# A change to a kernel

A Trainium2 kernel in raw Bass. Each change is traced through the code before it is run; then its result is given, and at the end why.

## The inputs

From the reference program:

~~~python
D_MODEL = 1024
BATCH = 1
SEQ = 512
DEPTH = 2
CHUNK = 64
D_MIX = D_MODEL
D_CONV = D_MIX // 2
D_POOL = D_MIX - D_CONV
CONV_HEADS = 8
CONV_WIDTH = 31
POOL_WINDOWS = (2, 4, 8, 16)
N_POOL_GROUPS = len(POOL_WINDOWS)
POOL_GROUP = D_POOL // N_POOL_GROUPS
D_IN = 2 * D_CONV + D_POOL
PEER_HEADS = 8
N_KEYS = 128
N_EXPERTS = N_KEYS * N_KEYS
D_KEY = 256
D_HALF = D_KEY // 2
PEER_TOPK = 16
PEER_BLOCK = 128
EPS = 1e-6
kernel_name = "hybrid_conv_pool_peer_encoder"
_drawn_inputs = setup_inputs
def setup_inputs(seed: int = 0) -> dict:
    key = jax.random.key(seed)
    ks = jax.random.split(key, 24)
    f32 = jnp.float32
    D = D_MODEL
    def nrm(k, shape, scale):
        return jax.random.normal(k, shape, f32) * scale
    return {
        "x": nrm(ks[0], (BATCH, SEQ, D), 1.0),
        "c": nrm(ks[1], (BATCH, D), 1.0),
        "w_ada": nrm(ks[2], (DEPTH, D, 6 * D), 0.5 * D ** -0.5),
        "b_ada": nrm(ks[3], (DEPTH, 6 * D), 0.02),
        "norm1_g": 1.0 + nrm(ks[4], (DEPTH, D), 0.05),
        "norm2_g": 1.0 + nrm(ks[5], (DEPTH, D), 0.05),
        "w_in": nrm(ks[6], (DEPTH, D, D_IN), D ** -0.5),
        "w_out": nrm(ks[7], (DEPTH, D_MIX, D), D_MIX ** -0.5),
        "conv_w": nrm(ks[8], (DEPTH, CONV_WIDTH, D_CONV), CONV_WIDTH ** -0.5),
        "conv_b": nrm(ks[9], (DEPTH, D_CONV), 0.02),
        "conv_ln_g": 1.0 + nrm(ks[10], (DEPTH, D_CONV), 0.05),
        "conv_ln_b": nrm(ks[11], (DEPTH, D_CONV), 0.02),
        "pool_w": nrm(ks[12], (DEPTH, N_POOL_GROUPS, POOL_GROUP, POOL_GROUP), POOL_GROUP ** -0.5),
        "pool_b": nrm(ks[13], (DEPTH, N_POOL_GROUPS, POOL_GROUP), 0.02),
        "pool_scale": 1.0 + nrm(ks[14], (DEPTH, D_POOL), 0.1),
        "peer_wq": nrm(ks[15], (DEPTH, D, PEER_HEADS * D_KEY), D ** -0.5),
        "peer_keys": nrm(ks[16], (DEPTH, PEER_HEADS, 2, N_KEYS, D_HALF), D_HALF ** -0.5),
        "peer_u": nrm(ks[17], (DEPTH, N_EXPERTS, D), D ** -0.5),
        "peer_v": nrm(ks[18], (DEPTH, N_EXPERTS, D), (PEER_HEADS * PEER_TOPK) ** -0.5),
        "final_g": 1.0 + nrm(ks[19], (D,), 0.05),
    }
def setup_inputs(seed=0):
    import zlib
    import numpy as np
    out = dict(_drawn_inputs(seed))
    spreads = {}
    factors = {'norm1_g': 3.355,
     'norm2_g': 8.0,
     'conv_b': 8.0,
     'conv_ln_g': 5.498,
     'conv_ln_b': 8.0,
     'pool_b': 8.0,
     'peer_wq': 2.858,
     'peer_keys': 2.828,
     'peer_u': 3.158,
     'peer_v': 2.842}
    for name, (base, spread) in spreads.items():
        noise = np.random.default_rng([zlib.crc32(name.encode()), seed]).standard_normal(out[name].shape)
        drawn = base * np.exp(spread * noise) if base else spread * noise
        out[name] = __import__('jax').numpy.asarray(drawn.astype(out[name].dtype))
    for name, factor in factors.items():
        out[name] = (out[name] * factor).astype(out[name].dtype)
    return out
~~~

## The kernel

This version passes the check below. Parts that the changes do not touch are left out, as marked.

~~~python
from contextlib import ExitStack
import concourse.bass as bass
from concourse import mybir
ALU = mybir.AluOpType
ACT = mybir.ActivationFunctionType
AX_X = mybir.AxisListType.X
F32 = mybir.dt.float32
F32R = mybir.dt.float32r
F16 = mybir.dt.float16
U32 = mybir.dt.uint32
I32 = mybir.dt.int32
P = 128
LOWEST = -3.4028234e38
GATE_UP = 16384.0
COL_NORM1, COL_NORM2, COL_BADA = 0, 8, 16
COL_CONVB, COL_LNG, COL_LNB, COL_POOLB, COL_POOLS, COL_CONVW = 64, 68, 72, 76, 80, 84
def hybrid_encoder(nc, x_in, c_in, ada_t, win_t, wout_t, wq_t, u_t, v_t, keys_in, poolw_in, small_in,
                   finalg_in, ident_in, out):
    DEPTH, N_ADA = ada_t.shape[0], ada_t.shape[1]
    D = ada_t.shape[3]
    KC = D // P
    LAST = DEPTH - 1
    T = x_in.shape[2]
    N_WIN, N_WOUT, N_WQ, N_U, N_V = (w.shape[1] for w in (win_t, wout_t, wq_t, u_t, v_t))
    CONV = N_WIN // 3
    TAPS = 31
    WINDOWS = (2, 4, 8, 16)
    HEADS, TOPK = N_WQ // 2, 16
    SEGS = 2 * HEADS
    TT = T // P
    EPS = 1e-6
    RING = 4
    SHARED = 4
    PE_TAPS = TAPS + SHARED
    OWN_LOW = N_WIN + 2
    SUM_LAG = 3
    ADDED = 5
    TAPS_PER_LOW = 6
    GATED_AT = {18: 1, 34: 2, 50: 3}
    BEGUN = 2
    EARLY_LATER = 4
    LATER_SLOTS = 4
    UPAD, ZPAD = TAPS - 1, max(WINDOWS)
# ... lines 44 to 56 left out
    RETRIEVING = 14 * N_U // 32
    EXTRA = 16
    TG = T - P
    TD = TG - EXTRA
    PICKS = HEADS * TOPK
# ... lines 62 to 64 left out
    ROWS = 4
    EARLY_ROWS = 12
    FETCHED = TURNS - EARLY_ROWS
    TOK = 8
    GTOK = 64
    GBLOCKS = TG // GTOK
    EARLY, LATE = RETRIEVING + 2 * RING, TG // TOK
    G_OF = [(GBLOCKS + 1) // 2, GBLOCKS // 2]
    EARLY_FROM = 12
    FULL_FROM = EARLY_FROM + EARLY_ROWS
    CELLS_AHEAD = 5
    assert ROWS == RING and EARLY_ROWS <= N_U - EARLY - LATE
# ... lines 77 to 82 stand in the diff
    with ctx:
        def sb(name, shape, dt=F32):
            return ctx.enter_context(nc.sbuf_tensor(name, shape, dt))
        def sem(name):
            return ctx.enter_context(nc.semaphore(name))
        x = sb("x", [P, KC, T])
        h = sb("h", [P, KC, T])
        h_hi = sb("h_hi", [P, KC, T], F32R)
        h_lo = sb("h_lo", [P, KC, T], F32R)
# ... lines 92 to 94 left out
        v_hi = sb("v_hi", [P, 2, T], F32R)
        v_lo = sb("v_lo", [P, 2, T], F32R)
        norm_tmp = sb("norm_tmp", [P, 4, T])
        scratch = sb("scratch", [P, 32 * T])
        u_pad = sb("u_pad", [P, CONV, UPAD + T])
        z_pad = sb("z_pad", [P, CONV, ZPAD + T])
        keys = sb("keys", [P, SEGS * P])
        small = sb("small", [P, COL_CONVW + CONV * TAPS])
        ones = sb("ones", [P, P])
        ident = sb("ident", [P, P])
        iota_b = sb("iota_b", [P, P], F16)
        iota_f = sb("iota_f", [P, 16])
# ... lines 107 to 116 left out
        def part(at, n):
            return scratch[:, at * T:(at + n) * T]
        mix = part(0, 8).rearrange("p (c t) -> p c t", t=T)
        sq = part(8, 8).rearrange("p (c t) -> p c t", t=T)
        conv_y = part(16, 4).rearrange("p (c t) -> p c t", t=T)
        pooled = part(20, 4).rearrange("p (c t) -> p c t", t=T)
        psum_a = part(24, 3)[:, 0:2 * (ZPAD + T)].rearrange("p (c t) -> p c t", t=ZPAD + T)
        conv_odd = part(27, 1)
        sig = part(28, 2).rearrange("p (c t) -> p c t", t=T)
        poolw = part(30, 1).rearrange("p (g d) -> p g d", d=P)
        iota_i = part(31, 1)[:, 0:P].bitcast(I32)
        def tap(i):
            return part(8 + i // TT, 1)[:, i % TT * P:(i % TT + 1) * P] if i < TAPS else \
                part(31, 1)[:, (i - TAPS) * P:(i - TAPS + 1) * P]
        ada = part(16, 8).rearrange("p (s c) -> p s c", c=D)
        q_t = part(0, 16).rearrange("p (n t) -> p n t", t=T)
        ada_next = part(0, 2 * NEXT_SLOTS).rearrange("p (s c) -> p s c", c=D)
        scores = part(16, 16).rearrange("p (a s k) -> p a s k", a=TT, s=SEGS)
        g_out = part(0, 32).rearrange("p (b i t) -> p b i t", b=2, t=GTOK)
        ga_in = part(0, RING)[:, 0:RING * TG].rearrange("p (s t) -> p s t", t=TG)
        g_in = part(RING, RING)[:, 0:RING * TG].rearrange("p (s b t) -> p s b t", s=2, b=GBLOCKS)
        own_x, own_y = part(26, 2), part(28, 2)
        v_rows = v_t.rearrange("l e p d -> (l e p) d")
        ga_cells = ga_dram.rearrange("e p t -> (e p t)").unsqueeze(1)
        u_flat, z_flat = (t[:, :, :].rearrange("p c t -> p (c t)") for t in (u_pad, z_pad))
        own_rows = [u_flat[:, 0:D], u_flat[:, D:2 * D], z_flat[:, 0:D], part(24, 2)]
# ... lines 143 to 149 stand in the diff
        early_rows = [hf[:, n * D:(n + 1) * D] for n in range(4)] + [part(8 + 2 * n, 2) for n in range(8)]
# ... lines 151 to 163 stand in the diff
        big2 = z_pad[:, :, :].rearrange("p c t -> p (c t)")[:, 0:SEGS * P]
        def later(n):
            s = n % LATER_SLOTS
            if EARLY_LATER <= n < 3 * KC:
# ... lines 168 to 175 stand in the diff
        x_landed, const_landed, cond_landed = sem("x_landed"), sem("const_landed"), sem("cond_landed")
        small_landed, poolw_landed, keys_landed = sem("small_landed"), sem("poolw_landed"), sem("keys_landed")
        consts_made, cond_ready = sem("consts_made"), sem("cond_ready")
        x_new = sem("x_new")
# ... lines 180 to 182 left out
        dve_step, act_step, pool_step = sem("dve_step"), sem("act_step"), sem("pool_step")
# ... lines 184 to 196 left out
        hi_ready_h, lo_ready_h = sem("hi_ready_h"), sem("lo_ready_h")
        q_ready, score_product, score_ready = sem("q_ready"), sem("score_product"), sem("score_ready")
        split_hi, chunk_done, gelu_done = sem("split_hi"), sem("chunk_done"), sem("gelu_done")
        ga_stored = [sem(f"ga_stored{s}") for s in range(RING)]
# ... lines 201 to 206 stand in the diff
        w_step, v_high, w_ready = sem("w_step"), sem("v_high"), sem("w_ready")
        own_ready, own_spread, early_landed = sem("own_ready"), sem("own_spread"), sem("early_landed")
        early_cells = [sem(f"early_cells{n}") for n in range(EARLY_ROWS // ROWS)]
        early_weighed, early_used = sem("early_weighed"), sem("early_used")
# ... lines 211 to 230 left out
        def _(sp):
            sp.dma_start(x[:, :, :], x_in).then_inc(x_landed, 16)
            sp.dma_start(cond[:, :], c_in.to_broadcast([P, D])).then_inc(cond_landed, 16)
# ... lines 234 to 245 left out
            with sp.Fori(0, DEPTH) as l:
# ... lines 247 to 286 left out
                with sp.If(l < LAST):
                    sp.wait_ge(score_ready, 4 * TT * l + 4 * TT)
# ... lines 289 to 292 left out
                    with sp.Fori(0, NEXT_ROUNDS // 2) as q:
                        for half in range(2):
                            for s in range(RING):
                                load_next(q + 1, RING * half + s)
                            up_round(2 * q + (NEXT_FROM + half))
# ... lines 298 to 300 left out
                def load_back(first, n):
# ... lines 302 to 307 left out
                    sp.dma_start(ga_in[:, slot, :], ga_dram[c][:, 0:TG]).then_inc(ga_landed[slot], 16)
# ... lines 309 to 329 left out
        def _(pe):
# ... lines 331 to 338 left out
            def sum_square(n_norm, k):
                pe.wait_ge(squared, KC * n_norm + (k + 1))
                mm = sums(sq, k, k, KC - 1)
                if k == KC - 1:
                    mm.then_inc(summed, 1)
            def spread_roots(n_root):
                pe.wait_ge(roots_made, n_root + 1)
                for a in range(TT):
                    root_a = norm_tmp[:, 1, 2 * TT + a:2 * TT + a + 1]
                    mm = pe.matmul(bank[:, 1, a * P:(a + 1) * P], root_a.to_broadcast([P, P]), ident[:, :],
                                   start=True, stop=True)
                mm.then_inc(spread, 1)
            def first_two(l, stage, order, h_base):
# ... lines 352 to 362 left out
                for n in range(2):
                    for i, k in enumerate(order):
                        if n == 0:
                            pe.wait_ge(lo_ready_h, 3 * KC * l + h_base + (i + 1))
                        mm = pe.matmul(bank[:, 2 + n, :], w_hi[:, n, k * P:(k + 1) * P], h_lo[:, k, :],
                                       start=False, stop=(i == KC - 1))
                    mm.then_inc(chunk_done, 1)
# ... lines 370 to 379 left out
            def other_half(l):
# ... lines 381 to 391 left out
                for n in range(2):
                    for k in range(CONV):
                        if n == 0:
                            pe.wait_ge(lo_ready_h, 3 * KC * l + KC + CONV + (k + 1))
                        mm = pe.matmul(bank[:, 2 + n, :], w_hi[:, n, k * P:(k + 1) * P], h_lo[:, k, :],
                                       start=False, stop=(k == CONV - 1))
                    mm.then_inc(chunk_done, 1)
            def product(l, first, n, to):
                b = n % 2
                wait_hi(pe, l, first, n)
                for k in range(KC):
                    for part_h in (h_hi, h_lo):
                        pe.matmul(to, w_hi[:, b, k * P:(k + 1) * P], part_h[:, k, :],
                                  start=(k == 0 and part_h is h_hi), stop=False)
                wait_lo(pe, l, first, n)
                for k in range(KC):
                    mm = pe.matmul(to, w_lo[:, b, k * P:(k + 1) * P], h_hi[:, k, :], start=False, stop=(k == KC - 1))
                mm.then_inc(chunk_done, 1)
            for k in range(KC):
                sum_square(0, k)
            with pe.Fori(0, DEPTH) as l:
# ... lines 413 to 421 left out
                for k in range(TAPS):
                    mm = pe.matmul(bank[:, 1, :], tap(k), u_pad[:, CONV - 1, k:k + T], start=(k == 0), stop=(k == TAPS - 1))
                mm.then_inc(conv_last, 1)
# ... lines 425 to 428 left out
                for i in range(SHARED):
                    k = TAPS - SHARED + i
                    mm = pe.matmul(bank[:, 2, :], tap(TAPS + i), u_pad[:, CONV - 2, k:k + T],
                                   start=(i == 0), stop=(i == SHARED - 1))
                mm.then_inc(conv_part, 1)
                for n, j in enumerate([0, 1, CONV - 1, CONV - 2]):
# ... lines 435 to 438 left out
                    mm = sums(conv_y, n, j, CONV - 1)
                mm.then_inc(ln_summed, 1)
                pool_half(l, 0)
                pe.wait_ge(centered, CONV * l + CONV)
                for j in range(CONV):
                    pe.wait_ge(ln_squared, CONV * l + (j + 1))
                    mm = sums(sq, j, j, CONV - 1)
                mm.then_inc(ln_summed, 1)
# ... lines 447 to 454 left out
                for n, k in enumerate([0] + list(range(ADDED + 1, KC))):
                    pe.wait_ge(squared, KC * (2 * l + 1) + (k + 1))
                    mm = sums(sq, n, k, KC - ADDED - 1)
                mm.then_inc(summed, 1)
# ... lines 459 to 466 left out
                for a in range(TT):
                    if a >= 2:
                        pe.wait_ge(score_ready, 4 * TT * l + 4 * (a - 1))
                    for s in range(SEGS):
                        mm = pe.matmul(bank[:, 4 * (a % 2) + s // 4, (s % 4) * P:(s % 4 + 1) * P],
                                       q_t[:, s, a * P:(a + 1) * P], keys_v[:, s, :], start=True, stop=True)
                        if s % 4 == 3:
                            mm.then_inc(score_product, 1)
# ... lines 475 to 477 left out
                pe.wait_ge(score_ready, 4 * TT * l + 4 * TT)
# ... lines 479 to 483 left out
                for n, src in enumerate((i1_f, i2_f, gate)):
                    for a in range(TT):
                        mm = pe.transpose(bank[:, 2 + n, a * P:(a + 1) * P], src[:, a, :], ident[:, :])
                mm.then_inc(turned, 1)
                for s in range(RING):
                    up_chunk(RETRIEVING // RING + 1, s)
                with pe.Fori(0, LATE // RING) as r:
                    for s in range(RING):
                        up_chunk(r + EARLY // RING, s)
                        b = s % 2
                        pe.wait_ge(hot_ready, LATE * l + RING * r + s + 1)
# ... lines 495 to 502 stand in the diff
                        up_chunk(r, s)
                def down_chunk(r, s, first=False):
                    b = s % 2
                    wait_hi(pe, l, r, stages["v"] + s)
# ... lines 507 to 514 left out
                    for k in range(KC):
                        mm = pe.matmul(bank[:, k, 0:TD], w_lo[:, b, k * P:(k + 1) * P], v_hi[:, b, 0:TD],
                                       start=False, stop=False)
                    mm.then_inc(chunk_done, 1)
                pe.wait_ge(gate_copied, LATE * l + LATE + 2)
# ... lines 520 to 532 left out
                for k in range(KC):
# ... lines 534 to 536 left out
                    pe.matmul(bank[:, k, TD:TG], own_x[:, k * P:(k + 1) * P], fold[:, :], start=True, stop=True)
                    pe.matmul(bank[:, k, TG:T], own_y[:, k * P:(k + 1) * P], ident[:, :], start=True, stop=True)\
# ... lines 539 to 546 left out
        def _(act):
            def copy(to, of):
                return act.activation(to, of, ACT.Copy)
# ... lines 550 to 558 left out
            def root(n_root):
                act.preload_act_table(ACT.Sqrt)
                act.wait_ge(var_ready, n_root + 1)
                act.activation(norm_tmp[:, 1, TT:2 * TT], norm_tmp[:, 1, 0:TT], ACT.Sqrt).then_inc(root_ready, 1)
# ... lines 563 to 565 left out
            with act.Fori(0, DEPTH) as l:
# ... lines 567 to 577 left out
                def shift_hi(n_norm, col):
                    for k in range(KC):
                        act.wait_ge(scaled, KC * n_norm + (k + 1))
                        act.activation(h_hi[:, k, :], h[:, k, :], ACT.Identity, bias=mod[:, col + k:col + k + 1])\
# ... lines 582 to 588 left out
                def begin_taps(j):
                    act.wait_ge(u_ready, CONV * l + (j + 1))
                    at = COL_CONVW + j * TAPS
                    act.activation(conv_y[:, j, :], u_pad[:, j, 0:T], ACT.Identity, scale=small[:, at:at + 1],
# ... lines 593 to 595 left out
                    act.activation(conv_y[:, CONV - 1, :] if j == 1 else conv_odd, u_pad[:, j, 1:1 + T], ACT.Copy,
                                   scale=small[:, at + 1:at + 2]).then_inc(taps_begun, 1)
                for n in range(N_WIN):
# ... lines 599 to 609 left out
                    for i in range(PE_TAPS * n // (N_WIN - 1), min(PE_TAPS * (n + 1) // (N_WIN - 1), PE_TAPS)):
                        j, k = (CONV - 1, i) if i < TAPS else (CONV - 2, i - SHARED)
                        at = COL_CONVW + j * TAPS + k
                        act.activation(tap(i), ident[:, :], ACT.Copy, scale=small[:, at:at + 1]).then_inc(taps_made, 1)
# ... lines 614 to 618 left out
                for g in range(CONV):
                    act.wait_ge(pool_product, CONV * l + (g + 1))
                    for to in (mix, h_hi):
                        ins = act.activation(to[:, CONV + g, :], bank[:, 4 + g, :], ACT.Identity, bias=pool_bias[:, g:g + 1],
                                             scale=small[:, COL_POOLS + g:COL_POOLS + g + 1])
                    ins.then_inc(hi_ready_h, 1)
# ... lines 625 to 653 left out
                for a in range(TT):
                    for b in range(4):
                        act.wait_ge(score_product, 4 * TT * l + (4 * a + b + 1))
                        copy(scores[:, a, 4 * b:4 * b + 4, :],
                             bank[:, 4 * (a % 2) + b, :].rearrange("p (s k) -> p s k", k=P)).then_inc(score_ready, 1)
# ... lines 659 to 668 left out
                act.wait_ge(retrieved, TT * l + TT)
# ... lines 670 to 676 left out
                for g in range(GROUPS):
                    for own, of in zip((own_i, own_e, own_g), (extra_i, extra_e, extra_g)):
                        act.dma_start(own[g * EXTRA:(g + 1) * EXTRA, 0:EXTRA_TURNS],
                                      of[P - EXTRA:P, g * EXTRA_TURNS:(g + 1) * EXTRA_TURNS]).then_inc(own_spread, 16)
                def gate_block(pair, b):
                    for n in range(GCH):
# ... lines 683 to 686 left out
                        act.wait_ge(gate_product, LATE * l + 2 * GCH * pair + (GCH * b + n + 3))
                        if n == 0:
                            act.wait_ge(g_stored[b], 16 * G_OF[b] * l + 16 * pair + 16)
                        for half in range(TOK // PER_BANK):
                            t0 = n * TOK + half * PER_BANK
                            ins = act.activation(g_out[:, b, :, t0:t0 + PER_BANK],
                                                 bank[:, 2 + 2 * (s % 2) + half, :].rearrange("p (t i) -> p i t", i=P),
                                                 ACT.Copy, scale=1.0 / GATE_UP)
                        ins.then_inc(gate_copied, 1)
                    act.wait_ge(gate_copied, LATE * l + 2 * GCH * pair + (GCH * b + GCH + 2))
# ... lines 697 to 700 left out
                with act.Fori((EARLY + LATE) // RING, N_U // RING - 1) as r:
# ... lines 702 to 728 left out
        def _(pool):
# ... lines 730 to 732 left out
            pool.tensor_copy(iota_f[:, :], iota_i[:, 0:16]).then_inc(pool_step, 1)
            pool.tensor_copy(iota_b[:, :], iota_i).then_inc(consts_made, 1)
            pool.memset(row_base[:, :], 0.0).then_inc(consts_made, 1)
            pool.wait_ge(consts_made, 3)
            pool.iota(iota_i[:, 0:1], [[1, 1]], base=T - P, channel_multiplier=1).then_inc(pool_step, 1)
            pool.wait_ge(pool_step, 3)
            pool.tensor_copy(own_token[:, :], iota_i[:, 0:1]).then_inc(consts_made, 1)
            for l in range(DEPTH):
# ... lines 741 to 745 left out
                def lo(first, n):
                    wait_hi(pool, l, first, n)
                    pool.tensor_tensor(w_lo[:, n % 2, :], ring[:, n % RING, :], w_hi[:, n % 2, :].bitcast(F32),
                                       ALU.subtract).then_inc(tile_used[n % RING], 1)
# ... lines 750 to 756 left out
                def fetch_rows(n, to, landed):
                    pool.indirect_dma_start(to, None, v_rows,
                                            bass.IndirectOffsetOnAxis(ap=own_i[:, n:n + 1].bitcast(U32), axis=0))\
                        .then_inc(landed, 16)
                def fetch_cell(n, landed):
                    pool.indirect_dma_start(own_w[:, n:n + 1], None, ga_cells,
                                            bass.IndirectOffsetOnAxis(ap=own_e[:, n:n + 1].bitcast(U32), axis=0))\
# ... lines 764 to 775 left out
                pool.wait_ge(gate_product, LATE * l + LATE + 2)
                for n in range(EARLY_ROWS):
# ... lines 778 to 780 left out
                    pool.wait_ge(split_hi, CHUNKS * l + (stages["u"] + EARLY + LATE + n + 1))
# ... lines 782 to 792 left out
                    fetch_rows(EARLY_ROWS + j, own_rows[j % ROWS], rows_landed[j % ROWS])
                    n = (j - RING * (EARLY_FROM - 5)) // RING
                    if j % RING == 0 and 0 <= n < EARLY_ROWS:
                        fetch_cell(n, early_cells[n // ROWS])
        @block.vector
# ... lines 798 to 804 stand in the diff
                dve.nop().then_inc(later_used[s], 1)
            for s in range(NEXT_SLOTS):
                dve.nop().then_inc(next_used[s], 1)
            dve.nop().then_inc(w_ready, RING)
            dve.nop().then_inc(rows_used, ROWS)
            dve.wait_ge(consts_made, 4)
            dve.tensor_scalar(inv_count[:, :], iota_f[:, :], 1.0, None, ALU.add).then_inc(dve_step, 1)
            dve.wait_ge(dve_step, 1)
            dve.reciprocal(inv_count[:, :], inv_count[:, :]).then_inc(dve_step, 1)
            dve.wait_ge(dve_step, 2)
# ... lines 815 to 817 left out
            dve.tensor_reduce(fold[:, :], ident[:, :].rearrange("p (g t) -> p t g", t=EXTRA), AX_X, ALU.add)\
               .then_inc(dve_step, 1)
            dve.wait_ge(dve_step, 3)
            FIRST = 3
            def modulate_later(n):
                dve.wait_ge(later_landed[n % LATER_SLOTS], 16 * (n // LATER_SLOTS) + 16)
                dve.scalar_tensor_tensor(later(n), later(n), 1.0, cond[:, :], ALU.mult, ALU.mult,
# ... lines 825 to 829 left out
            def modulate(s, m):
                dve.scalar_tensor_tensor(ada[:, s, :], ada[:, s, :], 1.0, cond[:, :], ALU.mult, ALU.mult,
                                         accum_out=mod_sum[:, bass.ds(m, 1)]).then_inc(ada_used[s], 1)
# ... lines 833 to 839 left out
            def count(ins):
                steps[0] += 1
                ins.then_inc(dve_step, 1)
            def rstd(l, n_root, width):
                v, r0, r, t = (norm_tmp[:, 1, n * TT:(n + 1) * TT] for n in range(4))
                def link(ins):
                    count(ins)
                    dve.wait_ge(dve_step, STEPS * l + (FIRST + steps[0]))
                for a in range(TT):
                    cols = slice(a * P, (a + 1) * P)
                    ins = dve.scalar_tensor_tensor(norm_tmp[:, 2, cols], bank[:, 0, cols], 1.0 / width, ident[:, :],
                                                   ALU.mult, ALU.mult, accum_out=t[:, a:a + 1])
                link(ins)
                dve.tensor_scalar(v, t, EPS, None, ALU.add).then_inc(var_ready, 1)
                dve.wait_ge(root_ready, n_root + 1)
                link(dve.reciprocal(r, r0))
                link(dve.tensor_tensor(t, r, r, ALU.mult))
                link(dve.scalar_tensor_tensor(t, t, -0.5, v, ALU.mult, ALU.mult))
                dve.scalar_tensor_tensor(r, t, 1.5, r, ALU.add, ALU.mult).then_inc(roots_made, 1)
# ... lines 859 to 864 left out
            def scale(n_root, coefs, done):
                r = roots(n_root)
                for k in range(KC):
                    dve.scalar_tensor_tensor(h[:, k, :], x[:, k, :], coefs[:, k:k + 1], r, ALU.mult, ALU.mult)\
                       .then_inc(done, 1)
            with dve.Fori(0, DEPTH) as l:
                def link(ins):
                    count(ins)
                    dve.wait_ge(dve_step, STEPS * l + (FIRST + steps[0]))
                def lo_h(n_norm, n, col):
                    for k in range(KC):
                        dve.wait_ge(hi_ready_h, 3 * KC * l + (n + k + 1))
                        dve.scalar_tensor_tensor(h_lo[:, k, :], h[:, k, :], mod[:, col + k:col + k + 1],
                                                 h_hi[:, k, :].bitcast(F32), ALU.add, ALU.subtract).then_inc(lo_ready_h, 1)
# ... lines 879 to 887 left out
                def add_bias(first, n):
                    link(dve.scalar_tensor_tensor(mod[:, first:first + n], mod_sum[:, first:first + n], 1.0,
                                                  small[:, COL_BADA + first:COL_BADA + first + n], ALU.mult, ALU.add))
                def gains(which, col, gain):
                    dve.scalar_tensor_tensor(coef[:, which, :], mod[:, col:col + KC], 1.0, small[:, gain:gain + KC],
                                             ALU.add, ALU.mult).then_inc(coef_ready, 1)
# ... lines 894 to 896 left out
                def lo(n):
                    wait_hi(dve, l, 0, n)
                    dve.tensor_tensor(w_lo[:, n % 2, :], ring[:, n % RING, :], w_hi[:, n % 2, :].bitcast(F32),
                                      ALU.subtract).then_inc(tile_used[n % RING], 1)
# ... lines 901 to 914 left out
                dve.tensor_tensor(pool_bias[:, :], small[:, COL_POOLB:COL_POOLB + CONV],
                                  small[:, COL_POOLS:COL_POOLS + CONV], ALU.mult).then_inc(pool_bias_ready, 1)
# ... lines 917 to 926 left out
                def conv(j, n_taps):
# ... lines 928 to 932 left out
                    for k in range(BEGUN if j >= 1 else 0, n_taps):
# ... lines 934 to 936 left out
                        if k >= (2 * BEGUN if j >= 1 else 2):
                            dve.wait_ge(dve_step, STEPS * l + (FIRST + steps[0] - 1))
                        if k == 0:
                            count(dve.tensor_scalar(acc, src, w, small[:, COL_CONVB + j:COL_CONVB + j + 1], ALU.mult, ALU.add))
                        elif k == 1:
                            count(dve.tensor_scalar(acc, src, w, None, ALU.mult))
                        else:
                            count(dve.scalar_tensor_tensor(acc, src, w, acc, ALU.mult, ALU.add))
# ... lines 945 to 950 left out
                    dve.wait_ge(dve_step, STEPS * l + (FIRST + steps[0]))
                    both = dve.tensor_tensor(conv_y[:, j, :], conv_y[:, j, :], odd, ALU.add)
                    if n_taps < TAPS:
                        link(both)
                        dve.wait_ge(conv_part, l + 1)
                        both = dve.tensor_tensor(conv_y[:, j, :], conv_y[:, j, :], bank[:, 2, :], ALU.add)
# ... lines 957 to 959 left out
                conv(0, TAPS)
                conv(1, TAPS)
                assert lows[0] == OWN_LOW, lows
                for g, w in enumerate(WINDOWS):
# ... lines 964 to 966 left out
                    while width < w:
                        dst = psum_a[:, flip, :]
                        link(dve.tensor_tensor(dst[:, ZPAD:], src[:, ZPAD:], src[:, ZPAD - width:ZPAD + T - width], ALU.add))
                        src, width, flip = dst, 2 * width, 1 - flip
                    head = psum_a[:, flip, ZPAD:ZPAD + w]
                    count(dve.scalar_tensor_tensor(pooled[:, g, :], src[:, ZPAD:], 1.0 / w, z_pad[:, g, ZPAD:],
                                                   ALU.mult, ALU.subtract))
                    link(dve.tensor_tensor(head, src[:, ZPAD:ZPAD + w], inv_count[:, 0:w], ALU.mult))
                    dve.tensor_tensor(pooled[:, g, 0:w], head, z_pad[:, g, ZPAD:ZPAD + w], ALU.subtract)\
                       .then_inc(pooled_ready, 1)
                    dve.wait_ge(pooled_ready, CONV * l + (g + 1))
                conv(2, TAPS - SHARED)
                dve.wait_ge(ln_summed, 2 * l + 1)
                for j in range(CONV):
                    dve.scalar_tensor_tensor(conv_y[:, j, :], bank[:, 0, :], -1.0 / (CONV * P), conv_y[:, j, :],
                                             ALU.mult, ALU.add).then_inc(centered, 1)
# ... lines 983 to 987 left out
                for j in range(CONV):
                    dve.tensor_tensor(conv_y[:, j, :], conv_y[:, j, :], r, ALU.mult).then_inc(normed, 1)
# ... lines 990 to 994 left out
                for n in range(N_WOUT):
                    k = n - 2
                    if 1 <= k <= ADDED:
# ... lines 998 to 1000 left out
                        dve.tensor_tensor(sq[:, 0, :], sq[:, 0, :], sq[:, k, :], ALU.add).then_inc(square_added, 1)
                    wait_product(dve, l, 0, stages["wout"] + n)
                    dve.scalar_tensor_tensor(x[:, n, :], bank[:, 2 + n % 6, :], mod[:, 2 * KC + n:2 * KC + n + 1],
                                             x[:, n, :], ALU.mult, ALU.add).then_inc(x_new, 1)
# ... lines 1005 to 1024 left out
                def every(n, make):
                    for s in range(n):
                        count(make(s))
                    dve.wait_ge(dve_step, STEPS * l + (FIRST + steps[0]))
                    settle(dve)
                def top16(n, values, spare, v_of, i_of):
                    every(n, lambda s: dve.max(v_of(s)[:, 0:8], values(s)))
                    every(n, lambda s: dve.max_index(i_of(s)[:, 0:8], v_of(s)[:, 0:8], values(s)))
                    every(n, lambda s: dve.match_replace(spare(s), v_of(s)[:, 0:8], values(s), LOWEST))
# ... lines 1034 to 1045 stand in the diff
                    settle(dve)
                    with dve.If(l < LAST):
                        for m in range(nexts[0], nexts[0] + n):
                            slot, turn = m % NEXT_SLOTS, m // NEXT_SLOTS
                            dve.wait_ge(next_landed[slot], 16 * (N_ADA // NEXT_SLOTS) * l + 16 * turn + 16)
                            dve.scalar_tensor_tensor(ada_next[:, slot, :], ada_next[:, slot, :], 1.0, cond[:, :],
                                                     ALU.mult, ALU.mult, accum_out=mod_sum[:, m:m + 1])\
                               .then_inc(next_used[slot], 1)
                    nexts[0] += n
                for a in range(TT):
# ... lines 1056 to 1082 stand in the diff
                assert nexts[0] == N_ADA, nexts
                dve.wait_ge(exp_done, l + 1)
                gate_v = gate.rearrange("p a (h k) -> p (a h) k", k=TOPK)
                link(dve.tensor_reduce(gsum, gate_v, AX_X, ALU.add))
                link(dve.reciprocal(ginv, gsum))
                dve.tensor_tensor(gate_v, gate_v, ginv.unsqueeze(2).to_broadcast([P, TT * HEADS, TOPK]), ALU.mult)\
                   .then_inc(gate_ready, 1)
                row_f, row_x, cell_f, cell_x = (rest[:, 512 + n * PICKS:512 + (n + 1) * PICKS] for n in range(4))
                for row, a in ((row_f, TT - 1), (row_x, TT - 2)):
                    ins = dve.scalar_tensor_tensor(row, i1_f[:, a, :], float(P), i2_f[:, a, :], ALU.mult, ALU.add)
                link(ins)
                for row, cell in ((row_f, cell_f), (row_x, cell_x)):
                    ins = dve.tensor_scalar(cell, row, float(T), own_token[:, 0:1], ALU.mult, ALU.add)
                link(ins)
                count(dve.tensor_scalar(cell_x, cell_x, float(-P), None, ALU.add))
                count(dve.tensor_scalar(row_x, row_x, row_base[:, 0:1], None, ALU.add))
                link(dve.tensor_scalar(row_f, row_f, row_base[:, 0:1], None, ALU.add))
                for to, of in ((own_i[:, EXTRA_TURNS:], row_f), (own_e[:, EXTRA_TURNS:], cell_f),
                               (extra_i, row_x), (extra_e, cell_x)):
                    dve.tensor_copy(to.bitcast(U32), of)
                count(dve.tensor_scalar(row_base[:, :], row_base[:, :], float(N_U * P), None, ALU.add))
                dve.wait_ge(gate_ready, l + 1)
                count(dve.tensor_copy(extra_g, gate[:, TT - 2, :]))
                link(dve.tensor_copy(own_g[:, EXTRA_TURNS:], gate[:, TT - 1, :]))
                dve.nop().then_inc(own_ready, 1)
# ... lines 1108 to 1116 stand in the diff
                    for s in range(RING):
                        b = s % 2
                        wait_hi(dve, l, r + (stages["u"] + EARLY) // RING, s)
# ... lines 1120 to 1133 stand in the diff
                    for s in range(ROWS):
                        dve.wait_ge(cells_landed[s], 16 * OF_SLOT * l + 16 * n + 16)
                    cols = bass.ds(ROWS * n + EARLY_ROWS, ROWS)
                    dve.tensor_tensor(own_w[:, cols], own_w[:, cols], own_g[:, cols], ALU.mult).then_inc(own_weighed, 1)
                def add(n, s, to):
# ... lines 1139 to 1141 left out
                    dve.scalar_tensor_tensor(to, own_rows[s], own_w[:, bass.ds(ROWS * n + (EARLY_ROWS + s), 1)], to,
                                             ALU.mult, ALU.add).then_inc(rows_used, 1)
                def add_early(n):
# ... lines 1145 to 1147 left out
                    if n % ROWS == 0:
                        dve.wait_ge(early_cells[n // ROWS], 16 * ROWS * l + 16 * ROWS)
                        dve.tensor_tensor(own_w[:, n:n + ROWS], own_w[:, n:n + ROWS], own_g[:, n:n + ROWS], ALU.mult)\
# ... lines 1151 to 1154 left out
                    dve.scalar_tensor_tensor(own_x, early_rows[n], own_w[:, n:n + 1], own_x, ALU.mult, ALU.add)\
                       .then_inc(early_used, 1)
                with dve.Fori((EARLY + LATE) // RING, N_U // RING) as r:
                    for s in range(RING):
                        wait_hi(dve, l, r + stages["u"] // RING, s)
                        dve.tensor_tensor(w_lo[:, s % 2, :], ring[:, s, :], w_hi[:, s % 2, :].bitcast(F32), ALU.subtract)\
# ... lines 1161 to 1163 left out
                for to in (own_x, own_y):
                    dve.memset(to, 0.0).then_inc(own_weighed, 1)
                def weights(r, s):
# ... lines 1167 to 1169 left out
                    dve.tensor_tensor(ga, ga, g_in[:, s // 2 % 2, :, s % 2 * GTOK:(s % 2 + 1) * GTOK], ALU.mult)\
                       .then_inc(w_step, 1)
                def low_halves(r, s):
                    b = s % 2
                    dve.wait_ge(v_high, N_V * l + RING * r + (s + 1))
                    dve.tensor_tensor(v_lo[:, b, 0:TD], ga_in[:, s, 0:TD], v_hi[:, b, 0:TD].bitcast(F32), ALU.subtract)\
                       .then_inc(w_ready, 1)
                    wait_hi(dve, l, r + stages["v"] // RING, s)
                    dve.tensor_tensor(w_lo[:, b, :], ring[:, s, :], w_hi[:, b, :].bitcast(F32), ALU.subtract)\
# ... lines 1179 to 1189 left out
                def extra_tokens(r, s):
                    if s == 0:
                        weigh(0 * l)
                    add(0 * l, s, own_x)
                def four_adds(r, s):
                    if s == 0:
                        weigh(r - 1)
                    add(r - 1, s, own_y)
# ... lines 1198 to 1201 left out
                def four_rounds(q, last=False):
                    for c in range(4 * RING):
                        def some_adds(r, s):
                            for m in range(5 * c // 4, 5 * (c + 1) // 4):
# ... lines 1206 to 1208 left out
                                add(n, m % ROWS, own_y)
# ... lines 1210 to 1224 left out
                for k in range(KC):
                    dve.wait_ge(down_done, KC * l + (k + 1))
                    dve.scalar_tensor_tensor(x[:, k, :], bank[:, k, :], mod[:, 5 * KC + k:5 * KC + k + 1],
                                             x[:, k, :], ALU.mult, ALU.add).then_inc(x_new, 1)
                assert steps[0] == STEPS, steps
# ... lines 1230 to 1277 left out
~~~

## The check

Each version is built for the chip and then run in the instruction-level simulator with its race detector on. The run must end, and the outputs must be finite and agree with the reference within bounds. A version can fail by a data race, a semaphore race, a deadlock, NaN or inf, wrong values, a read of memory that it has not written, or a refusal by the build. The simulator fills memory that was never written with NaN and refuses most reads of bytes that still belong to an earlier tile.

## Change 1, to the kernel above

~~~diff
--- before.py
+++ after.py
@@ -77,6 +77,9 @@
     assert RING * (FULL_FROM - 1) + 5 * (N_V // RING - FULL_FROM) == FETCHED
     GCH = GTOK // TOK
     PER_BANK = 512 // P
+    SIDE = 4
+    WIDE, NARROW, ROWS_WIDE = 16, 4, 3
+    CANDS = ROWS_WIDE * WIDE + (TOPK - ROWS_WIDE) * NARROW
     ga_dram = nc.dram_tensor("ga_scratch", [N_U, P, T], F32, kind="Internal").ap()
     g_dram = nc.dram_tensor("g_scratch", [GBLOCKS, P, N_U, GTOK], F32, kind="Internal").ap()
     ctx = ExitStack()
@@ -143,7 +146,10 @@
         own_i, own_e, own_g, own_w = (z_flat[:, D + n * TURNS:D + (n + 1) * TURNS] for n in range(4))
         extra_at = D + 4 * TURNS
         extra_i, extra_e, extra_g = (z_flat[:, extra_at + n * PICKS:extra_at + (n + 1) * PICKS] for n in range(3))
-        i1_t, i2_t, ghi_t, glo_t = (keys[:, n * T:n * T + TG] for n in range(4))
+        keys_h = keys[:, :].bitcast(F16)
+        i1_t, i2_t, ghi_t, glo_t = (keys_h[:, n * T:n * T + TG] for n in range(4))
+        iota_side = keys_h[:, 4 * T:4 * T + P * SIDE].rearrange("p (i j) -> p i j", j=SIDE)
+        iota_rank = keys_h[:, 5 * T:5 * T + TOPK * TOPK].rearrange("p (i k) -> p i k", k=TOPK)
         keys_v = keys[:, :].rearrange("p (s k) -> p s k", k=P)
         hf = h[:, :, :].rearrange("p c t -> p (c t)")
         i1_f, i2_f, gate = (hf[:, n * T:(n + 1) * T].rearrange("p (a m) -> p a m", a=TT) for n in range(3))
@@ -151,13 +157,14 @@
         rest = hf[:, 3 * T:8 * T]
         vals = rest[:, 0:256].rearrange("p (s k) -> p s k", k=TOPK)
         idx_u = rest[:, 256:512].bitcast(U32).rearrange("p (s k) -> p s k", k=TOPK)
-        idx_f = rest[:, 512:768].rearrange("p (s k) -> p s k", k=TOPK)
+        idx_h = rest[:, 512:640].bitcast(F16).rearrange("p (s k) -> p s k", k=TOPK)
+        ranks = rest[:, 640:768].bitcast(F16).rearrange("p (s k) -> p s k", k=TOPK)
         best = rest[:, 768:896].rearrange("p (s k) -> p s k", k=TOPK)
         bj = rest[:, 896:1024].bitcast(U32)
         ja_u = rest[:, 1024:1152].bitcast(U32)
         jb_u = rest[:, 1152:1280].bitcast(U32)
-        ja_f = rest[:, 1280:1408].rearrange("p (s k) -> p s k", k=TOPK)
-        jb_f = rest[:, 1408:1536].rearrange("p (s k) -> p s k", k=TOPK)
+        ja_f, jb_f = rest[:, 1280:1408], rest[:, 1408:1536]
+        j_f, j_at = rest[:, 1664:1792], rest[:, 1792:1920]
         gsum = rest[:, 1536:1536 + TT * HEADS]
         ginv = rest[:, 1600:1600 + TT * HEADS]
         big = u_pad[:, :, :].rearrange("p c t -> p (c t)")[:, 0:SEGS * P]
@@ -168,8 +175,8 @@
                 return hf[:, s * D:(s + 1) * D]
             return part((0 if n < EARLY_LATER else 16) + 2 * s, 2)
         hb = hf.bitcast(F16)
-        hot2 = hb[:, 0:2 * TOK * P].rearrange("p (b j i) -> p b j i", b=2, j=TOK)
-        hot1 = hb[:, 2 * TOK * P:6 * TOK * P].rearrange("p (b j q i) -> p b j q i", b=2, j=TOK, q=2)
+        hot2 = hb[:, 0:2 * TOK * P].rearrange("p (b g i j) -> p b g i j", b=2, i=P, j=SIDE)
+        hot1 = hb[:, 2 * TOK * P:6 * TOK * P].rearrange("p (b q g i j) -> p b q g i j", b=2, q=2, i=P, j=SIDE)
         bank = ctx.enter_context(nc.psum_tensor("bank", [P, 8, 512], F32))
         tile_landed = [sem(f"tile_landed{s}") for s in range(RING)]
         tile_used = [sem(f"tile_used{s}") for s in range(RING)]
@@ -201,6 +208,7 @@
         retrieved, exp_done, gate_ready = sem("retrieved"), sem("exp_done"), sem("gate_ready")
         turned = sem("turned")
         hot_ready, gate_product, gate_copied = sem("hot_ready"), sem("gate_product"), sem("gate_copied")
+        hot_step = sem("hot_step")
         g_stored = [sem(f"g_stored{b}") for b in range(2)]
         ga_landed = [sem(f"ga_landed{s}") for s in range(RING)]
         g_landed = [sem(f"g_landed{s}") for s in range(2)]
@@ -495,8 +503,9 @@
                         pe.wait_ge(gate_copied, LATE * l + RING * r + s + 1)
                         for j in range(TOK):
                             to = bank[:, 2 + 2 * b + j // PER_BANK, (j % PER_BANK) * P:(j % PER_BANK + 1) * P]
+                            g, i = j // SIDE, j % SIDE
                             for q in range(2):
-                                mm = pe.matmul(to, hot2[:, b, j, :], hot1[:, b, j, q, :], start=(q == 0), stop=(q == 1))
+                                mm = pe.matmul(to, hot2[:, b, g, :, i], hot1[:, b, q, g, :, i], start=(q == 0), stop=(q == 1))
                         mm.then_inc(gate_product, 1)
                 with pe.Fori((EARLY + LATE) // RING, N_U // RING) as r:
                     for s in range(RING):
@@ -798,7 +807,7 @@
         def _(dve):
             steps = [0]
             POOL_STEPS = sum(w.bit_length() - 1 + 2 for w in WINDOWS)
-            STEPS = 3 * 4 + 4 + (CONV - 1) * TAPS - SHARED + 1 - (CONV - 2) * BEGUN + POOL_STEPS + TT * (5 * (SEGS + HEADS) + 12) + 15
+            STEPS = 3 * 4 + 4 + (CONV - 1) * TAPS - SHARED + 1 - (CONV - 2) * BEGUN + POOL_STEPS + TT * (5 * (SEGS + HEADS) + 20) + 16
             for s in range(RING):
                 dve.nop().then_inc(ada_used[s], 1)
             for s in range(LATER_SLOTS):
@@ -1034,12 +1043,15 @@
                     every(n, lambda s: dve.max(v_of(s)[:, 8:16], spare(s)))
                     every(n, lambda s: dve.max_index(i_of(s)[:, 8:16], v_of(s)[:, 8:16], spare(s)))
                 big_s = big.rearrange("p (s k) -> p s k", k=P)
-                big_c = big.rearrange("p (s k) -> p s k", k=TOPK * TOPK)
-                big_4 = big.rearrange("p (s i j) -> p s i j", i=TOPK, j=TOPK)
-                eq_4 = big2.rearrange("p (s i j) -> p s i j", i=TOPK, j=TOPK)
-                shape4 = [P, HEADS, TOPK, TOPK]
+                big_c = big[:, 0:HEADS * CANDS].rearrange("p (s k) -> p s k", k=CANDS)
+                eq_4 = big2.bitcast(F16)[:, 0:SEGS * TOPK * TOPK].rearrange("p (s i k) -> p s i k", i=TOPK, k=TOPK)
+                shape4 = [P, SEGS, TOPK, TOPK]
+                wide = [P, HEADS, ROWS_WIDE, WIDE]
+                narrow = [P, HEADS, TOPK - ROWS_WIDE, NARROW]
                 v2 = vals.rearrange("p (h e) k -> p h e k", e=2)
-                i2 = idx_f.rearrange("p (h e) k -> p h e k", e=2)
+                ranks_2 = ranks.rearrange("p (h e) k -> p h e k", e=2)
+                def heads(of):
+                    return of.rearrange("p (h k) -> p h k", k=TOPK)
                 bj_v = bj.rearrange("p (s k) -> p s k", k=TOPK)
                 nexts = [0]
                 def next_modulation(n):
@@ -1056,27 +1068,50 @@
                     dve.wait_ge(score_ready, 4 * TT * l + 4 * (a + 1))
                     settle(dve)
                     sc_a = scores[:, a, :, :]
-                    sc_c = sc_a.rearrange("p s k -> p (s k)").rearrange("p (s k) -> p s k", k=TOPK * TOPK)
+                    sc_c = sc_a.rearrange("p s k -> p (s k)")[:, 0:HEADS * CANDS].rearrange("p (s k) -> p s k", k=CANDS)
                     top16(SEGS, lambda s: sc_a[:, s, :], lambda s: big_s[:, s, :], lambda s: vals[:, s, :],
                           lambda s: idx_u[:, s, :])
                     next_modulation(4 if a < TT - 1 else 3)
-                    link(dve.tensor_tensor(big_4, v2[:, :, 0, :].unsqueeze(3).to_broadcast(shape4),
-                                           v2[:, :, 1, :].unsqueeze(2).to_broadcast(shape4), ALU.add))
+                    at = ROWS_WIDE * WIDE
+                    count(dve.tensor_tensor(big_c[:, :, 0:at].rearrange("p h (i j) -> p h i j", j=WIDE),
+                                            v2[:, :, 0, 0:ROWS_WIDE].unsqueeze(3).to_broadcast(wide),
+                                            v2[:, :, 1, :].unsqueeze(2).to_broadcast(wide), ALU.add))
+                    link(dve.tensor_tensor(big_c[:, :, at:CANDS].rearrange("p h (i j) -> p h i j", j=NARROW),
+                                           v2[:, :, 0, ROWS_WIDE:TOPK].unsqueeze(3).to_broadcast(narrow),
+                                           v2[:, :, 1, 0:NARROW].unsqueeze(2).to_broadcast(narrow), ALU.add))
                     settle(dve)
                     top16(HEADS, lambda s: big_c[:, s, :], lambda s: sc_c[:, s, :], lambda s: best[:, s, :],
                           lambda s: bj_v[:, s, :])
                     next_modulation(3 if a < TT - 1 else 2)
+                    if a == 0:
+                        dve.wait_ge(score_ready, 4 * TT * l + 4 * TT)
+                        count(dve.tensor_copy(iota_rank, iota_b[:, 0:TOPK].unsqueeze(2).to_broadcast([P, TOPK, TOPK])))
                     count(dve.tensor_scalar(ja_u, bj, 4, None, ALU.logical_shift_right))
-                    link(dve.tensor_scalar(jb_u, bj, TOPK - 1, None, ALU.bitwise_and))
-                    count(dve.tensor_copy(idx_f[:, :, :], idx_u[:, :, :]))
-                    count(dve.tensor_copy(ja_f.rearrange("p s k -> p (s k)"), ja_u))
-                    link(dve.tensor_copy(jb_f.rearrange("p s k -> p (s k)"), jb_u))
-                    for half, (jf, to) in enumerate(((ja_f, i1_f), (jb_f, i2_f))):
-                        link(dve.tensor_tensor(eq_4, jf.unsqueeze(3).to_broadcast(shape4),
-                                               iota_f[:, :].unsqueeze(1).unsqueeze(1).to_broadcast(shape4), ALU.is_equal))
-                        link(dve.tensor_tensor(eq_4, eq_4, i2[:, :, half, :].unsqueeze(2).to_broadcast(shape4), ALU.mult))
-                        link(dve.tensor_reduce(to[:, a, :].rearrange("p (h k) -> p h k", k=TOPK), eq_4, AX_X, ALU.add))
-                        next_modulation(3 if a < TT - 1 else 2)
+                    count(dve.tensor_scalar(jb_u, bj, 2, None, ALU.logical_shift_right))
+                    count(dve.tensor_copy(idx_h[:, :, :], idx_u[:, :, :]))
+                    count(dve.tensor_copy(j_f, bj))
+                    count(dve.tensor_copy(ja_f, ja_u))
+                    link(dve.tensor_copy(jb_f, jb_u))
+                    link(dve.scalar_tensor_tensor(ja_f, jb_f, float(ROWS_WIDE - at // NARROW), ja_f, ALU.add, ALU.max))
+                    count(dve.tensor_copy(ranks_2[:, :, 0, :], heads(ja_f)))
+                    link(dve.tensor_scalar(j_at, ja_f, float(NARROW), float(at - NARROW * ROWS_WIDE), ALU.mult, ALU.add))
+                    link(dve.scalar_tensor_tensor(j_at, ja_f, float(WIDE), j_at, ALU.mult, ALU.min))
+                    link(dve.tensor_tensor(ranks_2[:, :, 1, :], heads(j_f), heads(j_at), ALU.subtract))
+                    link(dve.tensor_tensor(eq_4, ranks.unsqueeze(2).to_broadcast(shape4),
+                                           iota_rank.unsqueeze(1).to_broadcast(shape4), ALU.is_equal))
+                    link(dve.tensor_tensor(eq_4, eq_4, idx_h.unsqueeze(3).to_broadcast(shape4), ALU.mult))
+                    next_modulation(3 if a < TT - 1 else 2)
+                    half = TOPK // 2
+                    while half > 1:
+                        link(dve.tensor_tensor(eq_4[:, :, 0:half, :], eq_4[:, :, 0:half, :], eq_4[:, :, half:2 * half, :],
+                                               ALU.add))
+                        half //= 2
+                    eq_2 = eq_4.rearrange("p (h e) i k -> p h e i k", e=2)
+                    for e, to in enumerate((i1_f, i2_f)):
+                        ins = dve.tensor_tensor(heads(to[:, a, :]), eq_2[:, :, e, 0, :], eq_2[:, :, e, 1, :], ALU.add)
+                        count(ins)
+                    dve.wait_ge(dve_step, STEPS * l + (FIRST + steps[0]))
+                    next_modulation(3 if a < TT - 1 else 2)
                     dve.tensor_tensor(gate[:, a, :].rearrange("p (h k) -> p h k", k=TOPK), best[:, :, :],
                                       best[:, :, 0:1].to_broadcast([P, HEADS, TOPK]), ALU.subtract).then_inc(retrieved, 1)
                     dve.wait_ge(retrieved, TT * l + (a + 1))
@@ -1108,9 +1143,8 @@
                 dve.wait_ge(turned, l + 1)
                 count(dve.tensor_copy(i1_t, bank[:, 2, 0:TG]))
                 count(dve.tensor_copy(i2_t, bank[:, 3, 0:TG]))
-                gb = hf[:, 3 * T:4 * T].bitcast(F16)[:, 0:TG]
-                link(dve.tensor_scalar(gb, bank[:, 4, 0:TG], GATE_UP, None, ALU.mult))
-                link(dve.tensor_copy(ghi_t, gb))
+                count(dve.tensor_copy(iota_side, iota_b[:, :].unsqueeze(2).to_broadcast([P, P, SIDE])))
+                link(dve.tensor_scalar(ghi_t, bank[:, 4, 0:TG], GATE_UP, None, ALU.mult))
                 link(dve.scalar_tensor_tensor(glo_t, bank[:, 4, 0:TG], GATE_UP, ghi_t, ALU.mult, ALU.subtract))
                 settle(dve)
                 with dve.Fori(0, LATE // RING) as r:
@@ -1120,14 +1154,17 @@
                         dve.tensor_tensor(w_lo[:, b, :], ring[:, s, :], w_hi[:, b, :].bitcast(F32), ALU.subtract)\
                            .then_inc(tile_used[s], 1)
                         dve.wait_ge(gate_product, LATE * l + RING * r + (s + 1))
-                        for j in range(TOK):
-                            t = RING * TOK * r + (s * TOK + j)
-                            col = bass.ds(t, 1)
-                            dve.tensor_scalar(hot2[:, b, j, :], iota_b[:, :], i2_t[:, col], None, ALU.is_equal)
-                            for q, g_part in enumerate((ghi_t, glo_t)):
-                                ins = dve.tensor_scalar(hot1[:, b, j, q, :], iota_b[:, :], i1_t[:, col], g_part[:, col],
-                                                        ALU.is_equal, ALU.mult)
-                        ins.then_inc(hot_ready, 1)
+                        cols = bass.ds(RING * TOK * r + s * TOK, TOK)
+                        shape = [P, TOK // SIDE, P, SIDE]
+                        def along(of):
+                            return of[:, cols].rearrange("p (g j) -> p g j", j=SIDE).unsqueeze(2).to_broadcast(shape)
+                        table = iota_side.unsqueeze(1).to_broadcast(shape)
+                        dve.tensor_tensor(hot1[:, b, 1, :, :, :], table, along(i1_t), ALU.is_equal).then_inc(hot_step, 1)
+                        dve.tensor_tensor(hot2[:, b, :, :, :], table, along(i2_t), ALU.is_equal)
+                        dve.wait_ge(hot_step, LATE * l + RING * r + s + 1)
+                        dve.tensor_tensor(hot1[:, b, 0, :, :, :], hot1[:, b, 1, :, :, :], along(ghi_t), ALU.mult)
+                        dve.tensor_tensor(hot1[:, b, 1, :, :, :], hot1[:, b, 1, :, :, :], along(glo_t), ALU.mult)\
+                           .then_inc(hot_ready, 1)
                 OF_SLOT = FETCHED // ROWS
                 WEIGHED = 2 + OF_SLOT
                 def weigh(n):
~~~

### Trace

1. Diff inventory, in order.
- Constants: `SIDE = 4`, `WIDE, NARROW, ROWS_WIDE = 16, 4, 3`, `CANDS` = 3·16 + 13·4 = 100.
- `keys` is re-viewed as F16: `i1_t, i2_t, ghi_t, glo_t`, then `iota_side` and `iota_rank`.
- `rest` slices: `idx_f` becomes F16 `idx_h` and `ranks`. `ja_f`, `jb_f` become flat, and `j_f`, `j_at` are new.
- `hot2`, `hot1` are re-laid out as (b g i j) and (b q g i j).
- New semaphore `hot_step`. The PE matmul operands now have step SIDE.
- `STEPS`: 12 becomes 20 per `a`, and 15 becomes 16.
- `big_c`, `eq_4`, `shape4`, `sc_c` views change, and `eq_4` becomes F16 on `big2`.
- Retrieval: 100 candidates in place of 256, a new rank decode, and halving adds in place of `tensor_reduce`.
- Gate preparation: `gb` goes, `iota_side` is written, `ghi_t` is written directly.
- The one-hot loop: four wide `tensor_tensor` instructions in place of 24 `tensor_scalar`.

2. Spaces. `keys` holds 16·128 = 2048 fp32, so 4096 F16. The four rows start at 0, 512, 1024, 1536 and each is 384 long. `iota_side` is 2048..2559 and `iota_rank` is 2560..2815. None overlap and all are inside. `idx_h` needs 256 F16 = 128 words, 512:640; `ranks` fills 640:768. `gsum` is 1536:1568 and `ginv` 1600:1632, while `j_f` is 1664:1792 and `j_at` 1792:1920, inside the 2560 words of `rest`. `eq_4` needs 16·256 = 4096 F16 = 2048 words, exactly `big2`. `hot1` needs 2·2·2·128·4 = 4096, which equals 4·TOK·P; `hot2` needs 2048. The sizes agree.

3. Does dropping candidates lose a true top-16 pair? Both value lists are sorted, so pair (i, j) needs (i+1)(j+1) ≤ 16. Rows 0..2 keep all 16 columns. Row 3 needs j ≤ 3, and later rows need fewer. Four columns cover them.

4. Is the decode right? Let m = bj >> 2. The row is max(m − 9, bj >> 4), since 3 − 48/4 = −9. For bj = 47: m = 11, max(2, 2) = 2. For bj = 32: max(−1, 2) = 2. For bj = 48: max(3, 3) = 3. For bj = 99: max(15, 6) = 15. The start is min(16i, 4i + 36): i = 2 gives 32, i = 3 gives 48, i = 15 gives 96. bj = 99 gives column 3. The arithmetic holds.

5. Does the gather agree? `eq_4[s, i, k]` is `ranks[s, k] == i`, because `iota_rank` stores i over k. It is multiplied by `idx_h[s, i]` and summed over i by halves 8, 4, 2 and the final pair 0, 1. One term is nonzero and indices below 128 are exact in F16. Each halving add is linked. In-place adds write the same elements that they read as the first source, so the values stand.

6. `STEPS` recount, per `a`: 5·24 from the two `top16`; 2 candidate adds; 6 from `ja_u` to `jb_f`; 1 max; 4 for `ranks` and `j_at`; 2 for equality and product; 3 halvings; 2 finals. 2+6+1+4+2+3+2 = 20. The `a == 0` copy adds 1. Gate preparation has `i1_t`, `i2_t`, `iota_side`, `ghi_t`, `glo_t` = 5, as before. So 15 + 1 = 16, and `assert steps[0] == STEPS` gains no mismatch from the change.

7. `iota_rank` overwrites part of `keys` at `a == 0`. Are the PE's score reads finished? `dve.wait_ge(score_ready, 4 * TT * l + 4 * TT)` stands before it. ACT raises that after `score_product`, which comes from the last matmul of each group. PE's own waits there are on `score_ready`, which does not depend on a DVE step of this layer's retrieval, so no cycle arises. The reload of `keys` for the next layer is in left-out lines.

8. Same-engine reads after writes on DVE in the decode. The sequence is:
- `count(dve.tensor_scalar(ja_u, bj, 4, ...))`
- `count(dve.tensor_scalar(jb_u, bj, 2, ...))`
- `count(dve.tensor_copy(idx_h..., idx_u...))`
- `count(dve.tensor_copy(j_f, bj))`
- `count(dve.tensor_copy(ja_f, ja_u))`
- `link(dve.tensor_copy(jb_f, jb_u))`

`count` only increments; `link` increments and then waits. Before the change, the second line was `link(... jb_u ...)`, whose wait stood before `tensor_copy(..., ja_u)`. Does any wait now stand between the write of `ja_u` and its read? With the count at S before the group, `ja_u` makes S+1, `jb_u` S+2, `idx_h` S+3, `j_f` S+4, and the read of `ja_u` is issued next. No `wait_ge` lies among them. The first wait is the one in the link after `jb_f`, for S+6. The `a == 0` wait and its copy come before `ja_u`, so they order nothing here. `jb_u` to `jb_f` is equally uncovered.

9. Does distance close it? "VectorE: DVE Perf Modes" in the Trainium skill says that DRAIN does not make a same-engine read after write safe. It also says that one intervening DVE op removed the staleness measured on the chip, while the vendor's compiler still asks for a semaphore. Here three ops intervene, so silicon would probably read good values. The check, however, uses a race detector. The kernel's own conv chain waits for `steps[0] - 1`, that is, for an accumulator write two instructions back with one op in between. The same style is kept through `rstd` and the rest of the decode. Nothing in the printed lines orders the two pairs, so the detector has an unordered write and read of `ja_u` at the first `a`, layer 0.

10. The rest of the decode. `bj` is covered by the wait in `every`. `jb_f` and `ja_f` are linked before the max, `ranks` first half is covered by the `j_at` link, and both candidate adds are covered by the second one's link. These close.

11. The one-hot loop. `hot1[:, b, 1]` raises `hot_step`; the wait for `LATE * l + RING * r + s + 1` is 1 on the first trip, 48 on layer 0's last and 49 on layer 1's first, one increment each. Reads of `hot1[:, b, 1]` follow it. The last multiply overwrites what the previous op reads, a later write behind an earlier read on one engine with no wait between them. PE's use of slot b is guarded by the kept `gate_product` wait. `hot_ready` sits on the last DVE op, behind `hot2`. PE reads `[:, b, g, :, i]` with t = 4g + i, matching the (g j) split of the columns.

12. Legality. The patterns are at most four dims with partition, F16 in SBUF; the PSUM sources are fp32 with one PSUM input each. `ghi_t` at 16384 times a gate of at most 1 fits F16. No accumulating reduction in F16 remains. No refusal is seen.

13. Weighing. Arithmetic, spaces, counts and semaphores hold. The uncovered pairs `ja_u` → `ja_f` and `jb_u` → `jb_f` occur on every schedule, because the wait that used to separate them is gone. The forecast is a data race reported at the first retrieval block; the remaining doubt is whether the detector accepts engine order at that distance.

Verdict before the run: it fails with a data race (chance of passing: 12 in 100).

### Result

The version failed with a data race.

~~~text
RaceCondition: Single-core race (core 0)
READ(h) without proper synchronization with prior op WRITE(h) which is DVE instruction #406, but this READ is only synchronized with DVE instructions through #401.
Prior Instruction I-9073 : DVE TensorScalarPtr out=[dt.uint32@h_set+2560:[[4096, 128], [1, 128]]] in=[dt.uint32@h_set+2432:[[4096, 128], [1, 128]], 4] op0=AluOpType.logical_shift_right reverse0=False op1=AluOpType.bypass reverse1=False apply_transpose=False is_tensor_scalar_addr=False is_scalar_tensor_tensor=False is_tensor_tensor_scan=False negate_second_output=False  update:S[dve_step]++1
Current Instruction I-9077 : DVE TensorCopy out=[dt.float32@h_set+2816:[[4096, 128], [1, 128]]] in=[dt.uint32@h_set+2560:[[4096, 128], [1, 128]]]  update:S[dve_step]++1
~~~

## Trying a fix

Step 8 already found this. I-9073 writes `ja_u` (h_set+2560 is 3·512 + 1024), DVE #406; I-9077 copies it into `ja_f` at 2816, synchronized only through #401. One wait at the `j_f` copy also covers step 8's second pair, `jb_u` to `jb_f`.

~~~diff
--- before.py
+++ after.py
@@ -1090,5 +1090,5 @@
                     count(dve.tensor_scalar(jb_u, bj, 2, None, ALU.logical_shift_right))
                     count(dve.tensor_copy(idx_h[:, :, :], idx_u[:, :, :]))
-                    count(dve.tensor_copy(j_f, bj))
+                    link(dve.tensor_copy(j_f, bj))
                     count(dve.tensor_copy(ja_f, ja_u))
                     link(dve.tensor_copy(jb_f, jb_u))
~~~

The `link` waits until `ja_u`, `jb_u`, `idx_h` and `j_f` have all counted on `dve_step`, before either `ja_u` or `jb_u` is read. `link` calls `count` once, so the 20 per block and `STEPS` stay the same. The wait needs only earlier DVE steps, so it adds no cycle. What remains is a fault that the stop at the first block hid, in the halving adds, the one-hot loop or the left-out reload of `keys`; the printed waits cover the first. Chance of passing: 87 in 100.

The patched version passed the check.

The run confirms that one wait at `j_f` orders both pairs; the patched version was not run on a chip. It is a cure. It also waits for `idx_h` and `j_f`, which neither read needs. A `link` on `jb_u` would cover just the two shifts; that was not run. The forecast's "stop at the first block" is likely, but the message names no block.

## Why change 1 failed

The rule, from the message, is that issue order on DVE does not count as synchronization: a wait or an explicit drain must stand between the write and the read. Before the change the `link` on `jb_u` supplied the wait for both `ja_u` and `jb_u`.

On the chip the harm is doubtful. The Trainium skill's VectorE page says that one intervening DVE op removed the staleness that was measured, and three stand between each pair. It measured other pairs and says that the vendor's compiler still wants a semaphore. This pair on a chip: not run.

The trace in hindsight. The forecast of the failure was right. Step 8 decided it: it listed the six instructions and found no wait before "the read of `ja_u`", with the first one for S+6. The recount in step 6 agrees: 2+6+1+4+2+3+2 = 20, and the repair leaves it there, because `link` calls `count` once.

The result settles the doubt that step 13 leaves: the detector does not accept engine order with three ops between. The patched version holds the rest of the changed code and passed, so for the simulator it bears out what steps 2 to 7 and 10 to 12 expect. Step 7 left the reload of `keys` to lines not printed; the pass shows no fault there.

To carry over. When a change turns a `link` into a `count` or adds instructions behind it, list each value that the old wait covered and find the wait that now stands before its first read, on the same engine and on each other engine that reads it.
